# A change to a kernel

A Trainium2 kernel in raw Bass. Each change is traced through the code before it is run; then its result is given, and at the end why.

## The inputs

From the reference program:

~~~python
D_MODEL = 2048
BATCH = 1
SEQ = 256
DEPTH = 2
HEAD_DIM = 128
D_MIX = D_MODEL
A_VDIM = 2 * HEAD_DIM
A_HEADS = (D_MIX // 2) // A_VDIM
B_HEADS = (D_MIX // 4) // HEAD_DIM
C_HEADS = (D_MIX // 4) // HEAD_DIM
IDX_HEADS = 16
IDX_DIM = 128
D_FF = 4 * D_MODEL
N_BUCKETS = 32
MAX_DISTANCE = 128
N_BIAS_HEADS = A_HEADS + C_HEADS
TOPK_CAP = 256
Q_BLOCK = 128
ALPHA = (2 * DEPTH) ** 0.25
INIT_BETA = (8 * DEPTH) ** -0.25
LN_EPS = 1e-5
RMS_EPS = 1e-5
NEG_INF = -1e30
SPLIT_SIZES = [
    A_HEADS * 2 * HEAD_DIM,
    A_HEADS * 2 * HEAD_DIM,
    A_HEADS * A_VDIM,
    B_HEADS * HEAD_DIM,
    B_HEADS * HEAD_DIM,
    B_HEADS * HEAD_DIM,
    C_HEADS * HEAD_DIM,
    C_HEADS * HEAD_DIM,
    C_HEADS * HEAD_DIM,
    IDX_HEADS * IDX_DIM,
    IDX_DIM,
    IDX_HEADS,
]
N_IN = sum(SPLIT_SIZES)
SPLIT_POINTS = [int(v) for v in np.cumsum(SPLIT_SIZES)[:-1]]
kernel_name = 'hybrid_diff_stickbreak_dsa_deepnorm'
_drawn_inputs = setup_inputs
def setup_inputs(seed: int = 0) -> dict:
    key = jax.random.key(seed)
    ks = jax.random.split(key, 16)
    f32 = jnp.float32
    x = jax.random.normal(ks[0], (BATCH, SEQ, D_MODEL), f32)
    w_in = jax.random.normal(ks[1], (DEPTH, D_MODEL, N_IN), f32) * D_MODEL ** -0.5
    w_out = jax.random.normal(ks[2], (DEPTH, D_MIX, D_MODEL), f32) * (D_MIX ** -0.5 * INIT_BETA)
    lam_vecs = jax.random.normal(ks[3], (DEPTH, 4, HEAD_DIM), f32) * 0.1
    a_norm_g = 1.0 + 0.02 * jax.random.normal(ks[4], (DEPTH, A_VDIM), f32)
    b_norm_g = 1.0 + 0.02 * jax.random.normal(ks[5], (DEPTH, B_HEADS * HEAD_DIM), f32)
    c_norm_g = 1.0 + 0.02 * jax.random.normal(ks[6], (DEPTH, C_HEADS * HEAD_DIM), f32)
    idx_k_norm_g = 1.0 + 0.02 * jax.random.normal(ks[7], (DEPTH, IDX_DIM), f32)
    idx_k_norm_b = 0.02 * jax.random.normal(ks[8], (DEPTH, IDX_DIM), f32)
    ln1_g = 1.0 + 0.02 * jax.random.normal(ks[9], (DEPTH, D_MODEL), f32)
    ln1_b = 0.02 * jax.random.normal(ks[10], (DEPTH, D_MODEL), f32)
    w_up = jax.random.normal(ks[11], (DEPTH, D_MODEL, D_FF), f32) * D_MODEL ** -0.5
    w_down = jax.random.normal(ks[12], (DEPTH, D_FF, D_MODEL), f32) * (D_FF ** -0.5 * INIT_BETA)
    ln2_g = 1.0 + 0.02 * jax.random.normal(ks[13], (DEPTH, D_MODEL), f32)
    ln2_b = 0.02 * jax.random.normal(ks[14], (DEPTH, D_MODEL), f32)
    rel_bias = 0.2 * jax.random.normal(ks[15], (N_BUCKETS, N_BIAS_HEADS), f32)
    return {'x': x, 'w_in': w_in, 'w_out': w_out, 'lam_vecs': lam_vecs,
            'a_norm_g': a_norm_g, 'b_norm_g': b_norm_g, 'c_norm_g': c_norm_g,
            'idx_k_norm_g': idx_k_norm_g, 'idx_k_norm_b': idx_k_norm_b,
            'ln1_g': ln1_g, 'ln1_b': ln1_b, 'w_up': w_up, 'w_down': w_down,
            'ln2_g': ln2_g, 'ln2_b': ln2_b, 'rel_bias': rel_bias}
def setup_inputs(seed=0):
    import zlib
    import numpy as np
    out = dict(_drawn_inputs(seed))
    spreads = {}
    factors = {'a_norm_g': 7.092, 'b_norm_g': 7.67, 'c_norm_g': 6.163, 'idx_k_norm_b': 2.836}
    for name, (base, spread) in spreads.items():
        noise = np.random.default_rng([zlib.crc32(name.encode()), seed]).standard_normal(out[name].shape)
        drawn = base * np.exp(spread * noise) if base else spread * noise
        out[name] = __import__('jax').numpy.asarray(drawn.astype(out[name].dtype))
    for name, factor in factors.items():
        out[name] = (out[name] * factor).astype(out[name].dtype)
    return out
~~~

## The kernel

This version passes the check below. Parts that the changes do not touch are left out, as marked.

~~~python
import math
from contextlib import ExitStack
import concourse.bass as bass
import numpy as np
from concourse import mybir
F32 = mybir.dt.float32
F32R = mybir.dt.float32r
ALU = mybir.AluOpType
ACT = mybir.ActivationFunctionType
AX_X = mybir.AxisListType.X
P = 128
LN_EPS = 1e-5
RMS_EPS = 1e-5
NEG_INF = -1e30
TAKEN = -3e38
N_BUCKETS = 32
MAX_DISTANCE = 128
IDX_HEADS = 16
TOPK_CAP = 256
COLS = 512
PAIR = 2
RING = 4
ACT_STEPS_L = 21
DVE_STEPS_L = 152
WARM = 22
AHEAD = 2
def bucket_of(dist):
    half = N_BUCKETS // 2
    if dist < half:
        return max(dist, 0)
    f = np.float32
    large = half + int(f(np.log(f(dist) / f(half))) / f(math.log(MAX_DISTANCE / half)) * f(N_BUCKETS - half))
    return min(large, N_BUCKETS - 1)
def build(nc, x, w_in, w_out, lam_vecs, a_norm_g, b_norm_g, c_norm_g, idx_k_norm_g, idx_k_norm_b,
          ln1_g, ln1_b, w_up, w_down, ln2_g, ln2_b, rel_bias, out):
    _, SEQ, D = x.shape
    DEPTH, _, N_IN = w_in.shape
    D_FF = w_up.shape[2]
    HD = lam_vecs.shape[2]
    N_BIAS = rel_bias.shape[1]
    A_HEADS = D // 2 // (2 * HD)
    TOP_K = min(TOPK_CAP, SEQ // 4)
    SCALE = HD ** -0.5
    IDX_SCALE = IDX_HEADS ** -0.5 * HD ** -0.5
    ALPHA = (2 * DEPTH) ** 0.25
    LAM_INIT = [0.8 - 0.6 * math.exp(-0.3 * layer) for layer in range(DEPTH)]
    KT = D // P
    UNITS = KT // PAIR
    TT = SEQ // P
    HC = COLS // P
    LOAD = 4
    LOADS = KT // LOAD
# ... lines 53 to 55 left out
    A_Q, A_K, A_V, B_Q, B_K, B_V, C_Q, C_K, C_V, I_Q, I_K, I_W, END = at_
    assert END == N_IN
    KW = END - I_K
    GROUPS = [("C", C_Q, C_K, C_V), ("A", A_Q, A_K, A_V),
              ("A", A_Q + COLS, A_K + COLS, A_V + COLS), ("B", B_Q, B_K, B_V)]
    MIX_ROWS = [3 * D // 4 // P, 0, D // 4 // P, D // 2 // P]
    IDX_CHUNKS = IDX_HEADS // HC
    PROJ = [("token", I_K, KW)] + [("feature", I_Q + i * COLS, COLS) for i in range(IDX_CHUNKS)]
    FIRST = len(PROJ)
    for _, q0, k0, v0 in GROUPS:
        PROJ += [("feature", q0, COLS), ("feature", k0, COLS), ("token", v0, COLS)]
    N_PROJ = len(PROJ)
    N_OUT = D // COLS
    OUT0 = N_PROJ
    MLP0 = OUT0 + N_OUT
    QUARTERS = D_FF // D
    UPS = D // COLS
    Q_CHUNKS = UPS + N_OUT
    CHUNKS = MLP0 + QUARTERS * Q_CHUNKS
    KIND = [k for k, _, _ in PROJ] + ["token"] * N_OUT + ["feature"] * UPS + ["token"] * N_OUT + ["feature"]
    WIDTH = [w for _, _, w in PROJ] + [COLS] * (len(KIND) - N_PROJ)
# ... lines 77 to 85 left out
    U_Q = [USES[MLP0 + Q_CHUNKS][b] - USES[MLP0][b] for b in range(HC)]
    U_L = [USES[MLP0][b] + QUARTERS * U_Q[b] for b in range(HC)]
    assert BANKS[MLP0 + Q_CHUNKS] == BANKS[MLP0]
    FEATS = [sum(1 for k in KIND[:c] if k == "feature") for c in range(len(KIND))]
    F_Q, F_L = UPS, FEATS[MLP0] + QUARTERS * UPS
    UNIT_L, UNIT_Q = CHUNKS * UNITS, Q_CHUNKS * UNITS
    FREE_L, FREE_Q = CHUNKS * (UNITS - 1), Q_CHUNKS * (UNITS - 1)
    G = len(GROUPS)
    B_L = G * TT + QUARTERS * KT
    B_Q_ = KT
    T_L = 2 * TT * LOADS
    H_T = TT * LOADS
    N_SOFT = (G - 1) * TT
    with ExitStack() as ctx:
        def sb(name, shape, dt=F32):
            return ctx.enter_context(nc.sbuf_tensor(name, shape, dt))
        def sem(name):
            return ctx.enter_context(nc.semaphore(name))
# ... lines 104 to 142 left out
        pw = ctx.enter_context(nc.psum_tensor("pw", [P, HC, COLS], F32))
        pa = ctx.enter_context(nc.psum_tensor("pa", [P, HC, COLS], F32))
        skew = nc.dram_tensor("skew", [P * N_BIAS, 3 * P], F32, kind="Internal").ap()
        g_a, g_b, g_c = gains[:, 0:2 * HD], gains[:, 256:768], gains[:, 768:1280]
        g_ik, b_ik = gains[:, 1280:1408], gains[:, 1408:1536]
        s_all = work[:, 0:1536]
# ... lines 149 to 151 left out
        mid = work[:, 1536:3072]
# ... lines 153 to 182 left out
        idx_relu = sem("idx_relu")
        idx_added = sem("idx_added")
        scores_ps = sem("scores_ps")
        logits_ready = sem("logits_ready")
        exp_done = sem("exp_done")
        diff_ready = sem("diff_ready")
        pt_ps = sem("pt_ps")
        pt_sb = sem("pt_sb")
        z_ps = sem("z_ps")
        z_sb = sem("z_sb")
        log1p_done = sem("log1p_done")
        keep_ready = sem("keep_ready")
        after_ps = sem("after_ps")
        log_a = sem("log_a")
        a_exp = sem("a_exp")
        a_masked = sem("a_masked")
        o_ps = sem("o_ps")
        rows_scaled = sem("rows_scaled")
        rms_seed = sem("rms_seed")
# ... lines 202 to 217 left out
        dve_step = sem("dve_step")
        act_step = sem("act_step")
        stored = sem("stored")
        passed = sem("passed")
        N_CONSTS = 4
        class Now:
            def __init__(self):
                self.layer, self.quarter = 0, 0
            def value(self, n, per_layer, per_quarter=0):
                v = self.layer * per_layer
                if per_quarter and not (isinstance(self.quarter, int) and self.quarter == 0):
                    v = v + self.quarter * per_quarter
                return v + n
        class Steps:
            def __init__(self, eng, now, semaphore, per_layer):
                self.eng, self.now, self.sem, self.per_layer = eng, now, semaphore, per_layer
                self.n = self.setup = 0
            def did(self, ins):
                ins.then_inc(self.sem, 1)
                self.n += 1
            def wait(self):
                self.eng.wait_ge(self.sem, self.setup + self.now.value(self.n, self.per_layer))
        def apart(eng):
            eng.sem_inc(passed, 1)
# ... lines 242 to 244 left out
        def _(sp):
# ... lines 246 to 250 left out
            def load(c, s, src):
                sp.wait_ge(lo_ready, now.value(c * UNITS + LOAD // PAIR * (s + 1), UNIT_L, UNIT_Q))
                apart(sp)
                nc.sync.dma_start(raw[:, LOAD * s:LOAD * (s + 1), 0:WIDTH[c]], src).then_inc(landed[s], 16)
# ... lines 255 to 287 left out
            def mask(dst, cols, compare, base, mult, step_, fill, init):
                nonlocal n_step
                nc.gpsimd.memset(dst, init).then_inc(pool_step, 1)
                n_step += 1
                pool.wait_ge(pool_step, n_step)
                return nc.gpsimd.affine_select(out=dst, in_=dst, compare_op=compare, fill=fill, base=base,
                                               pattern=[[step_, cols]], channel_multiplier=mult)
# ... lines 295 to 324 left out
            def load_ln(g, b):
                for dst, src in ((ln_g, g), (ln_b, b)):
                    nc.gpsimd.dma_start(dst, src[bass.ds(now.layer, 1), :].broadcast_to([P, D])).then_inc(ln_landed, 16)
            def scale_y(n):
                pool.wait_ge(xt_ps, now.value(n * H_T, T_L))
                apart(pool)
                nc.gpsimd.tensor_scalar(y[:], y[:], ALPHA, 1.0, ALU.mult, ALU.mult).then_inc(y_scaled, 1)
            def add_offset(norm, tiles):
                for j in range(LOADS):
                    cols = slice(j * COLS, (j + 1) * COLS)
                    for t in tiles:
                        pool.wait_ge(gained, now.value((norm - 1) * H_T + TT * j + t + 1, T_L))
                        apart(pool)
                        nc.gpsimd.tensor_tensor(y[:, t, cols], y[:, t, cols], ln_b[:, cols], ALU.add).then_inc(x_ready[t], 1)
# ... lines 339 to 354 left out
        def _(pe):
# ... lines 356 to 395 left out
            def turn_x(norm, j):
                for t in range(TT):
                    n = TT * j + t
                    pe.wait_ge(x_ready[t], now.value(norm * LOADS + j + 1, 2 * LOADS))
                    if n >= HC:
                        pe.wait_ge(a_ready, now.value(norm * H_T + n - HC + 1, T_L))
                    for i in range(HC):
                        last = nc.tensor.transpose(pa[:, n % HC, i * P:(i + 1) * P],
                                                   y[:, t, (HC * j + i) * P:(HC * j + i + 1) * P], ident[:])
                    last.then_inc(xt_ps, 1)
            def keep_warm():
                for _ in range(WARM):
                    nc.tensor.matmul(pa[:, HC - 1, 0:P], ident[:], ident[:], start=True, stop=True)
            def taken(c):
                b = BANKS[c][-1]
                pe.wait_ge(bank_free[b], now.value(USES[c][b] + 2, U_L[b]))
            def turn_k_idx():
                pe.wait_ge(kidx_ready, now.value(1, 1))
                for t in range(TT):
                    last = nc.tensor.transpose(pa[:, 3, t * P:(t + 1) * P], ikw[:, t, 0:HD], ident[:])
                last.then_inc(kidx_ps, 1)
            def row_products(keys, done):
                for h in range(HC):
                    last = nc.tensor.matmul(pa[:, 0, h * P:(h + 1) * P], q_t[:, h, 0:P], keys(h)[:, 0:P], start=True, stop=True)
                last.then_inc(done, 1)
                for h in range(HC):
                    last = nc.tensor.matmul(pa[:, 1 + h // 2, h % 2 * SEQ:(h % 2 + 1) * SEQ], q_t[:, h, P:SEQ], keys(h),
                                            start=True, stop=True)
                last.then_inc(done, 1)
            def index_logits(i):
                taken(1 + i)
                if i == 0:
                    pe.wait_ge(kidx_sb, now.value(1, 1))
                else:
                    pe.wait_ge(idx_relu, now.value(TT * i, TT * IDX_CHUNKS))
                row_products(lambda h: k_idx_t[:], idx_ps)
# ... lines 432 to 447 left out
            def log_after():
                pe.wait_ge(keep_ready, now.value(1, 1))
                keep1 = top[:, 1024:1536].rearrange("p (h t) -> p h t", h=HC)
                for b in range(2):
                    nc.tensor.matmul(pa[:, b, :], later[:], top[:, b * COLS:(b + 1) * COLS], start=True, stop=False)
                    nc.tensor.matmul(pa[:, b, :].rearrange("p (h t) -> p h t", h=2)[:, :, P:SEQ], ones[:],
                                     keep1[:, 2 * b:2 * b + 2, :], start=False, stop=True)
                nc.tensor.matmul(pa[:, 2, :], later[:], top[:, 1024:1536], start=True, stop=True).then_inc(after_ps, 1)
            def turn_probs(g):
                heads = HC if GROUPS[g][0] == "C" else 2
                for t in range(TT):
                    if GROUPS[g][0] == "C":
                        pe.wait_ge(exp_done, now.value(TT * g + t + 1, N_SOFT))
                        src = (S0, S1)[t]
                    else:
                        pe.wait_ge(diff_ready, now.value(TT * (g - 1) + t + 1, 2 * TT))
                        src = (pd0, pd1)[t]
                    for i in range(heads * (t + 1)):
                        h, kt = divmod(i, t + 1)
                        last = nc.tensor.transpose(pa[:, t + i // HC, i % HC * P:(i % HC + 1) * P],
                                                   src[:, h, kt * P:(kt + 1) * P], ident[:])
                    last.then_inc(pt_ps, 1)
            def attend(g):
                kind = GROUPS[g][0]
                heads, width = (2, 2 * HD) if kind == "A" else (HC, HD)
                taken(FIRST + 3 * g + 2)
                if kind == "B":
                    pe.wait_ge(a_masked, now.value(1, 1))
                    a0 = mid[:, 0:1024].rearrange("p (h t) -> p h t", h=HC)
                    a1 = mid[:, 1024:1536].rearrange("p (h t) -> p h t", h=HC)
                for t in range(TT):
                    if kind != "B":
                        pe.wait_ge(pt_sb, now.value(TT * g + t + 1, N_SOFT))
                    for h in range(heads):
                        for kt in range(t + 1):
                            if kind == "B":
                                p_t = a0[:, h, t * P:(t + 1) * P] if kt == 0 else a1[:, h, :]
                            else:
                                o = heads * P * t + (h * (t + 1) + kt) * P
                                p_t = mid[:, o:o + P]
                            last = nc.tensor.matmul(pa[:, t, h * width:(h + 1) * width], p_t,
                                                    v_r[:, kt, h * width:(h + 1) * width], start=(kt == 0), stop=(kt == t))
                    last.then_inc(o_ps, 1)
            def turn_rows(g):
                for t in range(TT):
                    pe.wait_ge(rows_ready, now.value(TT * g + t + 1, TT * G))
                    for i in range(HC):
                        last = nc.tensor.transpose(pa[:, 2 + t, i * P:(i + 1) * P], rows[:, t, i * P:(i + 1) * P], ident[:])
                    last.then_inc(ot_ps, 1)
            with pe.Fori(0, DEPTH) as layer:
# ... lines 498 to 500 left out
                for c in range(MLP0):
                    for u in range(UNITS):
# ... lines 503 to 516 left out
                        for g in range(G):
                            v = FIRST + 3 * g + 2
                            kind = GROUPS[g][0]
                            if (c, u) == (v, 1):
                                scores(g)
                            if kind == "B" and (c, u) == (v, 6):
                                log_after()
                            if kind != "B" and (c, u) == (v + 1, 0):
                                turn_probs(g)
                            if (c, u) == (v + 1, 2):
                                attend(g)
                            if (c, u) == (v + 1, 5):
                                turn_rows(g)
                def mlp(first_quarter):
                    for j in range(Q_CHUNKS):
                        for u in range(UNITS):
                            if j < UPS:
                                if first_quarter and j == 0 and u % 2 == 0:
                                    pe.wait_ge(a_ready, now.value(H_T + u + 2, T_L))
                                feature_unit(MLP0 + j, u)
                                if first_quarter and j == 0 and u < 2:
                                    turn_x(1, u + 2)
                                continue
                            if j == UPS:
                                pe.wait_ge(b_ready, now.value(G * TT + PAIR * (u + 1), B_L, B_Q_))
                            token_unit(MLP0 + j, u, act_b)
# ... lines 543 to 552 left out
        def _(act):
            now = Now()
            steps = Steps(act, now, act_step, ACT_STEPS_L)
            nc.scalar.preload_act_table_set("natural_log_exp_and_others")
            def split_hi(c, u):
                slot, width = u % RING * PAIR, WIDTH[c]
                if u % (LOAD // PAIR) == 0:
                    act.wait_ge(landed[u * PAIR // LOAD], now.value(16 * (c + 1), 16 * CHUNKS, 16 * Q_CHUNKS))
                if u != RING - 1:
                    n = c * (UNITS - 1) + u + (UNITS - RING if u >= RING else UNITS - RING) + 1 if u < RING \
                        else (c + 1) * (UNITS - 1) + u - RING + 1
                    act.wait_ge(unit_free, now.value(n, FREE_L, FREE_Q))
                else:
                    b = BANKS[c - 1 if c > 0 else MLP0 + Q_CHUNKS - 1][-1]
                    act.wait_ge(bank_full[b], now.value(USES[c][b] + 1, U_L[b], U_Q[b]))
                nc.scalar.activation(w_hi[:, slot:slot + PAIR, 0:width], raw[:, PAIR * u:PAIR * (u + 1), 0:width], ACT.Copy) \
                    .then_inc(hi_ready, 1)
            def copy_halves(c):
                for n, b in enumerate(BANKS[c]):
                    act.wait_ge(bank_full[b], now.value(USES[c][b] + 2, U_L[b], U_Q[b]))
                    nc.scalar.activation(half[:, n, :], pw[:, b, SEQ:2 * SEQ], ACT.Copy).then_inc(half_copied, 1)
            def hidden_hi(c):
                for n in range(HC):
                    act.wait_ge(hid_ready, now.value(HC * (c - MLP0) + n + 1, HC * UPS * QUARTERS, HC * UPS))
                    nc.scalar.activation(act_b[:, HC * (c - MLP0) + n, 0, :], hidden[:, n, :], ACT.Copy).then_inc(b_hi, 1)
            def take_x(norm, j):
                for t in range(TT):
                    n = TT * j + t
                    act.wait_ge(xt_ps, now.value(norm * H_T + n + 1, T_L))
                    nc.scalar.activation(act_a[:, HC * j:HC * (j + 1), 0, t * P:(t + 1) * P],
                                         pa[:, n % HC, :].rearrange("p (i t) -> p i t", i=HC), ACT.Copy).then_inc(a_hi, 1)
            def power(src, n, scale):
                steps.did(nc.scalar.activation(seed_ln[:, 0:n], src, ACT.Ln, bias=eps[:], scale=scale))
                steps.wait()
                return nc.scalar.activation(seed[:, 0:n], seed_ln[:, 0:n], ACT.Exp, scale=-0.5)
            def index_relu(i):
                for t in range(TT):
                    act.wait_ge(idx_ps, now.value(TT * i + t + 1, TT * IDX_CHUNKS))
                    if i > 0:
                        act.wait_ge(idx_added, now.value(TT * (i - 1) + t + 1, TT * IDX_CHUNKS))
                    lo, hi = (0, 1) if t == 0 else (1, 3)
                    nc.scalar.activation(s_all[:, lo * COLS:hi * COLS], pa[:, lo:hi, :].rearrange("p b n -> p (b n)"), ACT.Relu) \
                        .then_inc(idx_relu, 1)
            def exps(g, t):
                act.wait_ge(logits_ready, now.value(TT * g + t + 1, N_SOFT))
                s = (S0, S1)[t]
                for h in range(HC):
                    last = nc.scalar.activation(s[:, h, :], s[:, h, :], ACT.Exp, bias=neg_max[:, t, h:h + 1],
                                                accum_out=denom[:, t, h:h + 1])
                last.then_inc(exp_done, 1)
            def copy_probs(g):
                heads = HC if GROUPS[g][0] == "C" else 2
                for t in range(TT):
                    act.wait_ge(pt_ps, now.value(TT * g + t + 1, N_SOFT))
                    n = heads * P * (t + 1)
                    o = heads * P * t
                    nc.scalar.activation(mid[:, o:o + n], pa[:, t:HC, :].rearrange("p b n -> p (b n)")[:, 0:n], ACT.Copy) \
                        .then_inc(pt_sb, 1)
            def stick_abs():
                act.wait_ge(z_ps, now.value(1, 1))
                nc.scalar.activation(s_all, pa[:, 0:3, :].rearrange("p b n -> p (b n)"), ACT.Copy, scale=SCALE).then_inc(z_sb, 1)
                act.wait_ge(z_sb, now.value(1, 1))
                steps.did(nc.scalar.activation(mid, s_all, ACT.Abs))
            def stick_log1p():
                steps.wait()
                steps.did(nc.scalar.activation(mid, mid, ACT.Exp, scale=-1.0))
                steps.wait()
                nc.scalar.activation(mid, mid, ACT.Ln, bias=1.0).then_inc(log1p_done, 1)
            def stick_exp():
                act.wait_ge(log_a, now.value(1, 1))
                nc.scalar.activation(mid, mid, ACT.Exp).then_inc(a_exp, 1)
            def square_sums(g):
                kind = GROUPS[g][0]
                for t in range(TT):
                    act.wait_ge(o_ps, now.value(TT * g + t + 1, TT * G))
                    if kind == "C":
                        act.wait_ge(rows_scaled, now.value(t + 1, TT))
                    for h in range(2 if kind == "A" else 1):
                        w = COLS // 2 if kind == "A" else COLS
                        src = (rows if kind == "C" else pa)[:, t, h * w:(h + 1) * w]
                        steps.did(nc.scalar.activation(junk[:, t * COLS + h * w:t * COLS + (h + 1) * w], src, ACT.Square,
                                                       accum_out=sumsq[:, 2 * t + h:2 * t + h + 1]))
                steps.wait()
                if kind == "A":
                    power(sumsq[:, 0:4], 4, 1.0 / (2 * HD)).then_inc(rms_seed, 1)
                else:
                    power(sumsq[:, 0:4:2], 2, 1.0 / COLS).then_inc(rms_seed, 1)
            def take_rows(g):
                for t in range(TT):
                    act.wait_ge(ot_ps, now.value(TT * g + t + 1, TT * G))
                    nc.scalar.activation(act_b[:, HC * g:HC * (g + 1), 0, t * P:(t + 1) * P],
                                         pa[:, 2 + t, :].rearrange("p (i t) -> p i t", i=HC), ACT.Copy).then_inc(b_hi, 1)
            def norm_seed(n):
                act.wait_ge(var_ready, now.value(n + 1, 3))
                power(mv[:, :, 1], TT, 1.0).then_inc(ln_seed, 1)
            def centre(norm, j):
                act.wait_ge(rstd_ready, now.value(norm, 2))
                for t in range(TT):
                    piece = y[:, t, j * COLS:(j + 1) * COLS]
                    nc.scalar.activation(piece, piece, ACT.Identity, bias=nmr[:, t:t + 1], scale=rstd[:, t:t + 1]) \
                        .then_inc(centred, 1)
            for j in range(LOADS // 2, LOADS):
                nc.scalar.dma_start(y[:, :, j * COLS:(j + 1) * COLS], x_v[:, :, j * COLS:(j + 1) * COLS]).then_inc(x_landed[j], 16)
            with act.Fori(0, DEPTH) as layer:
# ... lines 657 to 661 left out
                for c in range(MLP0):
                    for u in range(UNITS):
# ... lines 664 to 670 left out
                        if (c, u) == (2, 0):
                            act.wait_ge(kidx_ps, now.value(1, 1))
                            nc.scalar.activation(k_idx_t[:], pa[:, 3, 0:SEQ], ACT.Copy).then_inc(kidx_sb, 1)
                        if (c, u) == (2, 1):
                            act.wait_ge(lam_sum, now.value(1, 1))
                            nc.scalar.activation(lam[:], lam[:], ACT.Exp).then_inc(lam_exp, 1)
                        if 2 <= c < 2 + IDX_CHUNKS and u == 5:
                            if c == 2:
                                act.wait_ge(bias_ready, 1)
                            index_relu(c - 2)
                        for g in range(G):
# ... lines 682 to 685 left out
                                if (c, u) == (v, 7):
                                    exps(g, 1)
                                if (c, u) == (v + 1, 4):
                                    copy_probs(g)
                            else:
                                if (c, u) == (v, 5):
                                    stick_abs()
                                if (c, u) == (v, 6):
                                    stick_log1p()
                                if (c, u) == (v + 1, 2):
                                    stick_exp()
                            if (c, u) == (v + 1, 6):
                                square_sums(g)
                            if (c, u) == (v + 2, 0):
                                take_rows(g)
                for u in range(AHEAD):
                    split_hi(MLP0, u)
                norm_seed(1)
                for j in range(LOADS):
                    centre(1, j)
                    if j > 0:
                        take_x(1, j - 1)
                take_x(1, LOADS - 1)
                def mlp(last_quarter):
                    for j in range(Q_CHUNKS):
                        c = MLP0 + j
                        for u in range(AHEAD, UNITS):
                            split_hi(c, u)
                        if not (last_quarter and j == Q_CHUNKS - 1):
                            for u in range(AHEAD):
                                split_hi(c + 1, u)
                        if j < UPS:
                            copy_halves(c)
                            hidden_hi(c)
                with act.Fori(0, QUARTERS - 1) as quarter:
                    now.quarter = quarter
                    mlp(False)
                now.quarter = QUARTERS - 1
                mlp(True)
# ... lines 725 to 730 left out
        def _(dve):
            now = Now()
            steps = Steps(dve, now, dve_step, DVE_STEPS_L)
            V = nc.vector
            def did(ins):
                steps.did(ins)
            dve.sem_inc(lo_ready, UNITS)
            for b in range(HC):
                dve.sem_inc(bank_free[b], 1)
            def split_lo(c, u):
                slot, width = u % RING * PAIR, WIDTH[c]
                dve.wait_ge(hi_ready, now.value(c * UNITS + u + 1, UNIT_L, UNIT_Q))
                V.tensor_tensor(w_lo[:, slot:slot + PAIR, 0:width], raw[:, PAIR * u:PAIR * (u + 1), 0:width],
                                w_hi[:, slot:slot + PAIR, 0:width].bitcast(F32), ALU.subtract).then_inc(lo_ready, 1)
            def full(c, b):
                dve.wait_ge(bank_full[b], now.value(USES[c][b] + 2, U_L[b], U_Q[b]))
            def add_halves(c, dst):
                for n, b in enumerate(BANKS[c]):
                    dve.wait_ge(half_copied, now.value(HC * FEATS[c] + n + 1, HC * F_L, HC * F_Q))
                    V.tensor_tensor(dst[:, n, :], pw[:, b, 0:SEQ], half[:, n, :], ALU.add).then_inc(bank_free[b], 1)
            def take_values(c):
                for t in range(TT):
                    full(c, BANKS[c][t])
                    V.tensor_copy(v_r[:, t, :], pw[:, BANKS[c][t], :]).then_inc(bank_free[BANKS[c][t]], 1)
            def take_hidden(c):
                for n, b in enumerate(BANKS[c]):
                    dve.wait_ge(half_copied, now.value(HC * FEATS[c] + n + 1, HC * F_L, HC * F_Q))
                    V.tensor_tensor(hidden[:, n, :], pw[:, b, 0:SEQ], half[:, n, :], ALU.add).then_inc(bank_free[b], 1)
                    dve.wait_ge(bank_free[b], now.value(USES[c][b] + 2, U_L[b], U_Q[b]))
                    V.scalar_tensor_tensor(out=hidden[:, n, :], in0=hidden[:, n, :], scalar=0.0, in1=hidden[:, n, :],
                                           op0=ALU.max, op1=ALU.mult).then_inc(hid_ready, 1)
                for n in range(HC):
                    k = HC * (c - MLP0) + n
                    dve.wait_ge(b_hi, now.value(G * TT + k + 1, B_L, B_Q_))
                    V.tensor_tensor(act_b[:, k, 1, :], hidden[:, n, :], act_b[:, k, 0, :].bitcast(F32), ALU.subtract) \
                        .then_inc(b_ready, 1)
            def add_to_y(c, n, with_stats):
                for t in range(TT):
                    b = BANKS[c][t]
                    full(c, b)
                    piece = y[:, t, n * COLS:(n + 1) * COLS]
                    V.tensor_tensor(piece, piece, pw[:, b, :], ALU.add).then_inc(bank_free[b], 1)
                    if with_stats:
                        dve.wait_ge(bank_free[b], now.value(USES[c][b] + 2, U_L[b], U_Q[b]))
                        did(V.bn_stats(stats[:, t, n, :], piece))
            def take_x_lo(norm, j):
                for t in range(TT):
                    n = TT * j + t
                    dve.wait_ge(a_hi, now.value(norm * H_T + n + 1, T_L))
                    V.tensor_tensor(act_a[:, HC * j:HC * (j + 1), 1, t * P:(t + 1) * P],
                                    pa[:, n % HC, :].rearrange("p (i t) -> p i t", i=HC),
                                    act_a[:, HC * j:HC * (j + 1), 0, t * P:(t + 1) * P].bitcast(F32), ALU.subtract) \
                        .then_inc(a_ready, 1)
            def refine(src, n, scale, eps_value):
                did(V.tensor_scalar(var[:, 0:n], src, scale, eps_value, ALU.mult, ALU.add))
                did(V.tensor_tensor(step[:, 0:n], seed[:, 0:n], seed[:, 0:n], ALU.mult))
                steps.wait()
                did(V.tensor_tensor(step[:, 0:n], step[:, 0:n], var[:, 0:n], ALU.mult))
                steps.wait()
                did(V.tensor_scalar(step[:, 0:n], step[:, 0:n], -0.5, 1.5, ALU.mult, ALU.add))
                steps.wait()
                did(V.tensor_tensor(rstd[:, 0:n], step[:, 0:n], seed[:, 0:n], ALU.mult))
                steps.wait()
            def aggregate(norm):
                steps.wait()
                apart(dve)
                for t in range(TT):
                    last = V.bn_aggr(mv[:, t, :], stats[:, t, :, :].rearrange("p a b -> p (a b)"))
                last.then_inc(var_ready, 1)
                dve.wait_ge(ln_seed, now.value(norm + 1, 3))
                refine(mv[:, :, 1], TT, 1.0, LN_EPS)
                V.scalar_tensor_tensor(out=nmr[:], in0=mv[:, :, 0], scalar=-1.0, in1=rstd[:, 0:TT],
                                       op0=ALU.mult, op1=ALU.mult).then_inc(rstd_ready, 1)
                dve.wait_ge(ln_landed, now.value(32 * norm, 64))
            def gain(norm, j):
                cols = slice(j * COLS, (j + 1) * COLS)
                for t in range(TT):
                    dve.wait_ge(centred, now.value((norm - 1) * H_T + TT * j + t + 1, T_L))
                    V.tensor_tensor(y[:, t, cols], y[:, t, cols], ln_g[:, cols], ALU.mult).then_inc(gained, 1)
                    if norm == 2 and t == 1:
                        dve.wait_ge(gained, now.value((norm - 1) * H_T + TT * j + t + 1, T_L))
                        V.tensor_tensor(y[:, t, cols], y[:, t, cols], ln_b[:, cols], ALU.add).then_inc(x_ready[t], 1)
            def lambda_sums():
                dve.wait_ge(lam_landed, now.value(16, 16))
                did(V.tensor_tensor(lam_products, lam_pairs[:, :, 0, :], lam_pairs[:, :, 1, :], ALU.mult))
                steps.wait()
                V.tensor_reduce(lam[:], lam_products, AX_X, ALU.add).then_inc(lam_sum, 1)
            def lambda_value():
                dve.wait_ge(lam_exp, now.value(1, 1))
                did(V.tensor_scalar(neg_lam[:], lam[:, 1:2], lam[:, 0:1], neg_init[:, bass.ds(now.layer, 1)],
                                    ALU.subtract, ALU.add))
            def take_ikw():
                for t in range(TT):
                    full(0, BANKS[0][t])
                    V.tensor_copy(ikw[:, t, :], pw[:, BANKS[0][t], 0:KW]).then_inc(bank_free[BANKS[0][t]], 1)
                    dve.wait_ge(bank_free[BANKS[0][t]], now.value(USES[0][BANKS[0][t]] + 2, U_L[BANKS[0][t]]))
                    did(V.bn_stats(stats[:, t, 0, :], ikw[:, t, 0:HD]))
                steps.wait()
                apart(dve)
                for t in range(TT):
                    last = V.bn_aggr(mv[:, t, :], stats[:, t, 0, :])
                last.then_inc(var_ready, 1)
# ... lines 833 to 865 left out
            def top_k_round():
                for t in range(TT):
                    did(V.max(best[:, t, :], score_t[t]))
                steps.wait()
                apart(dve)
                for t in range(TT):
                    did(V.match_replace(score_t[t], best[:, t, :], score_t[t], TAKEN))
                steps.wait()
            def penalty():
                did(V.tensor_scalar(score[:], score[:], TAKEN / 2, NEG_INF, ALU.is_gt, ALU.mult))
                steps.wait()
            def logits(g, t):
                kind = GROUPS[g][0]
# ... lines 879 to 884 left out
                if kind == "C":
                    did(V.scalar_tensor_tensor(out=s, in0=ps, scalar=SCALE, in1=bias[:, A_HEADS:A_HEADS + HC, first:SEQ],
                                               op0=ALU.mult, op1=ALU.add))
                    steps.wait()
                    did(V.tensor_tensor(s, s, score_t[t].unsqueeze(1).broadcast_to([P, HC, n]), ALU.add))
                else:
                    for h in range(2):
                        did(V.scalar_tensor_tensor(
                            out=s[:, 2 * h:2 * h + 2, :], in0=ps[:, 2 * h:2 * h + 2, :], scalar=SCALE,
                            in1=bias[:, 2 * (g - 1) + h:2 * (g - 1) + h + 1, first:SEQ].broadcast_to([P, 2, n]),
                            op0=ALU.mult, op1=ALU.add))
                steps.wait()
                V.tensor_reduce(neg_max[:, t, :], s, AX_X, ALU.max, negate=True).then_inc(logits_ready, 1)
            def difference(g, t):
                dve.wait_ge(exp_done, now.value(TT * g + t + 1, N_SOFT))
                did(V.reciprocal(r_den[:, t, :], denom[:, t, :]))
                steps.wait()
                did(V.tensor_scalar(r_den[:, t, 1:HC:2], r_den[:, t, 1:HC:2], neg_lam[:], None, ALU.mult))
                s, pd = (S0, S1)[t], (pd0, pd1)[t]
                for h in range(2):
                    did(V.tensor_scalar(pd[:, h, :], s[:, 2 * h, :], r_den[:, t, 2 * h:2 * h + 1], None, ALU.mult))
                steps.wait()
                for h in range(2):
                    last = V.scalar_tensor_tensor(out=pd[:, h, :], in0=s[:, 2 * h + 1, :], scalar=r_den[:, t, 2 * h + 1:2 * h + 2],
                                                  in1=pd[:, h, :], op0=ALU.mult, op1=ALU.add)
                last.then_inc(diff_ready, 1)
            def scale_rows(g):
                did(V.reciprocal(r_den[:].rearrange("p t h -> p (t h)"), denom[:].rearrange("p t h -> p (t h)")))
                steps.wait()
                for t in range(TT):
                    dve.wait_ge(o_ps, now.value(TT * g + t + 1, TT * G))
                    V.tensor_tensor(rows[:, t, :].rearrange("p (h d) -> p h d", h=HC),
                                    pa[:, t, :].rearrange("p (h d) -> p h d", h=HC),
                                    r_den[:, t, :].unsqueeze(2).broadcast_to([P, HC, HD]), ALU.mult).then_inc(rows_scaled, 1)
            def finish_rows(g):
                kind = GROUPS[g][0]
                dve.wait_ge(rms_seed, now.value(g + 1, G))
                if kind == "A":
                    refine(sumsq[:, 0:4], 4, 1.0 / (2 * HD), RMS_EPS)
                    did(V.tensor_scalar(rstd[:, 0:4], rstd[:, 0:4], one_less[:, bass.ds(now.layer, 1)], None, ALU.mult))
                    steps.wait()
                else:
                    refine(sumsq[:, 0:4:2], 2, 1.0 / COLS, RMS_EPS)
                for t in range(TT):
                    parts = 2 if kind == "A" else 1
                    w = COLS // parts
                    for h in range(parts):
                        src = (rows if kind == "C" else pa)[:, t, h * w:(h + 1) * w]
                        gain = {"A": g_a, "B": g_b, "C": g_c}[kind]
                        last = V.scalar_tensor_tensor(out=rows[:, t, h * w:(h + 1) * w], in0=src,
                                                      scalar=rstd[:, parts * t + h:parts * t + h + 1], in1=gain,
                                                      op0=ALU.mult, op1=ALU.mult)
                    last.then_inc(rows_ready, 1)
            def take_rows_lo(g):
                for t in range(TT):
                    dve.wait_ge(b_hi, now.value(TT * g + t + 1, B_L))
                    V.tensor_tensor(act_b[:, HC * g:HC * (g + 1), 1, t * P:(t + 1) * P],
                                    pa[:, 2 + t, :].rearrange("p (i t) -> p i t", i=HC),
                                    act_b[:, HC * g:HC * (g + 1), 0, t * P:(t + 1) * P].bitcast(F32), ALU.subtract) \
                        .then_inc(b_ready, 1)
            diag0 = slice(0, P)
            def stick_logs():
                dve.wait_ge(log1p_done, now.value(1, 1))
                did(V.scalar_tensor_tensor(out=top, in0=s_all, scalar=0.0, in1=mid, op0=ALU.max, op1=ALU.add))
                did(V.scalar_tensor_tensor(out=mid, in0=s_all, scalar=0.0, in1=mid, op0=ALU.min, op1=ALU.subtract))
                steps.wait()
                mask_later(top).then_inc(keep_ready, 1)
            def mask_later(buf):
                d0 = buf[:, 0:1024].rearrange("p (h t) -> p h t", h=HC)[:, :, diag0]
                d1 = buf[:, 1024:1536].rearrange("p (h t) -> p h t", h=HC)
                m = below[:].unsqueeze(1).broadcast_to([P, HC, P])
                did(V.tensor_tensor(d0, d0, m, ALU.mult))
                return V.tensor_tensor(d1, d1, m, ALU.mult)
            def stick_log_a():
                dve.wait_ge(after_ps, now.value(1, 1))
                V.tensor_tensor(mid, mid, pa[:, 0:3, :].rearrange("p b n -> p (b n)"), ALU.subtract).then_inc(log_a, 1)
            def stick_mask():
                dve.wait_ge(a_exp, now.value(1, 1))
                mask_later(mid).then_inc(a_masked, 1)
            setup = 0
            def setup_did(ins):
                nonlocal setup
                ins.then_inc(dve_step, 1)
                setup += 1
                dve.wait_ge(dve_step, setup)
# ... lines 970 to 974 left out
            steps.setup = setup
            dve.wait_ge(consts, N_CONSTS)
            with dve.Fori(0, DEPTH) as layer:
                now.layer = layer
                for c in range(MLP0):
                    for u in range(UNITS):
                        if c == 0 and u < LOADS:
                            take_x_lo(0, u)
                        split_lo(c, u)
                        if u == AHEAD - 1 and c > 0:
                            if c == 1:
                                take_ikw()
                            elif KIND[c - 1] == "feature":
                                first = FIRST <= c - 1 and (c - 1 - FIRST) % 3 == 1
                                add_halves(c - 1, k_t if first else q_t)
                            elif c - 1 < OUT0:
                                take_values(c - 1)
                            else:
                                if c - 1 == OUT0:
# ... lines 994 to 1008 left out
                        for g in range(G):
# ... lines 1010 to 1015 left out
                                    logits(g, 1)
                            if kind == "A":
                                if (c, u) == (v, 7):
                                    difference(g, 0)
                                if (c, u) == (v + 1, 0):
                                    difference(g, 1)
                            if kind == "C" and (c, u) == (v + 1, 6):
                                scale_rows(g)
                            if kind == "B":
                                if (c, u) == (v, 7):
                                    stick_logs()
                                if (c, u) == (v + 1, 2):
                                    stick_log_a()
                                if (c, u) == (v + 1, 3):
                                    stick_mask()
                            if (c, u) == (v + 1, 7):
                                finish_rows(g)
                            if (c, u) == (v + 2, 0):
                                take_rows_lo(g)
                for u in range(AHEAD):
                    split_lo(MLP0, u)
                add_to_y(MLP0 - 1, N_OUT - 1, True)
                aggregate(1)
                for j in range(LOADS):
                    gain(1, j)
                    if j > 0:
                        take_x_lo(1, j - 1)
                take_x_lo(1, LOADS - 1)
                def mlp(last_quarter):
                    for j in range(Q_CHUNKS):
                        c = MLP0 + j
                        for u in range(AHEAD, UNITS):
                            split_lo(c, u)
                        if not (last_quarter and j == Q_CHUNKS - 1):
                            for u in range(AHEAD):
                                split_lo(c + 1, u)
                        if j < UPS:
                            take_hidden(c)
                        else:
                            if j == UPS:
                                dve.wait_ge(y_scaled, now.value(2, 2))
                            add_to_y(c, j - UPS, last_quarter)
                with dve.Fori(0, QUARTERS - 1) as quarter:
                    now.quarter = quarter
# ... lines 1060 to 1067 left out
_INS = ['x', 'w_in', 'w_out', 'lam_vecs', 'a_norm_g', 'b_norm_g', 'c_norm_g', 'idx_k_norm_g', 'idx_k_norm_b',
        'ln1_g', 'ln1_b', 'w_up', 'w_down', 'ln2_g', 'ln2_b', 'rel_bias']
def kernel(**inputs):
# ... lines 1071 to 1076 left out
    for name in _INS:
        a = _np.ascontiguousarray(inputs[name])
        arrays[f"in_{name}_dram"] = a
        args.append(nc.dram_tensor(f"in_{name}_dram", a.shape, _mybir.dt.from_np(a.dtype), kind="ExternalInput").ap())
    shape = inputs['x'].shape
    args.append(nc.dram_tensor("out_0_dram", shape, _mybir.dt.from_np(_np.dtype('float32')), kind="ExternalOutput").ap())
# ... lines 1083 to 1086 left out
~~~

## The check

Each version is built for the chip and then run in the instruction-level simulator with its race detector on. The run must end, and the outputs must be finite and agree with the reference within bounds. A version can fail by a data race, a semaphore race, a deadlock, NaN or inf, wrong values, a read of memory that it has not written, or a refusal by the build. The simulator fills memory that was never written with NaN and refuses most reads of bytes that still belong to an earlier tile.

## Change 1, to the kernel above

~~~diff
--- before.py
+++ after.py
@@ -21,7 +21,8 @@
 PAIR = 2
 RING = 4
 ACT_STEPS_L = 21
-DVE_STEPS_L = 152
+DVE_STEPS_L = 153
+AHEAD_Q = 3
 WARM = 22
 AHEAD = 2
 def bucket_of(dist):
@@ -189,7 +190,6 @@
         pt_ps = sem("pt_ps")
         pt_sb = sem("pt_sb")
         z_ps = sem("z_ps")
-        z_sb = sem("z_sb")
         log1p_done = sem("log1p_done")
         keep_ready = sem("keep_ready")
         after_ps = sem("after_ps")
@@ -525,7 +525,7 @@
                                 turn_probs(g)
                             if (c, u) == (v + 1, 2):
                                 attend(g)
-                            if (c, u) == (v + 1, 5):
+                            if (c, u) == (v + 1, 4):
                                 turn_rows(g)
                 def mlp(first_quarter):
                     for j in range(Q_CHUNKS):
@@ -610,9 +610,7 @@
                         .then_inc(pt_sb, 1)
             def stick_abs():
                 act.wait_ge(z_ps, now.value(1, 1))
-                nc.scalar.activation(s_all, pa[:, 0:3, :].rearrange("p b n -> p (b n)"), ACT.Copy, scale=SCALE).then_inc(z_sb, 1)
-                act.wait_ge(z_sb, now.value(1, 1))
-                steps.did(nc.scalar.activation(mid, s_all, ACT.Abs))
+                steps.did(nc.scalar.activation(mid, pa[:, 0:3, :].rearrange("p b n -> p (b n)"), ACT.Abs, scale=SCALE))
             def stick_log1p():
                 steps.wait()
                 steps.did(nc.scalar.activation(mid, mid, ACT.Exp, scale=-1.0))
@@ -692,7 +690,7 @@
                                     stick_abs()
                                 if (c, u) == (v, 6):
                                     stick_log1p()
-                                if (c, u) == (v + 1, 2):
+                                if (c, u) == (v + 1, 1):
                                     stick_exp()
                             if (c, u) == (v + 1, 6):
                                 square_sums(g)
@@ -705,14 +703,15 @@
                     centre(1, j)
                     if j > 0:
                         take_x(1, j - 1)
+                split_hi(MLP0, AHEAD)
                 take_x(1, LOADS - 1)
                 def mlp(last_quarter):
                     for j in range(Q_CHUNKS):
                         c = MLP0 + j
-                        for u in range(AHEAD, UNITS):
+                        for u in range(AHEAD_Q if j == 0 else AHEAD, UNITS):
                             split_hi(c, u)
                         if not (last_quarter and j == Q_CHUNKS - 1):
-                            for u in range(AHEAD):
+                            for u in range(AHEAD_Q if j == Q_CHUNKS - 1 else AHEAD):
                                 split_hi(c + 1, u)
                         if j < UPS:
                             copy_halves(c)
@@ -943,8 +942,12 @@
                                     act_b[:, HC * g:HC * (g + 1), 0, t * P:(t + 1) * P].bitcast(F32), ALU.subtract) \
                         .then_inc(b_ready, 1)
             diag0 = slice(0, P)
+            def stick_scale():
+                dve.wait_ge(z_ps, now.value(1, 1))
+                did(V.tensor_scalar(s_all, pa[:, 0:3, :].rearrange("p b n -> p (b n)"), SCALE, None, ALU.mult))
             def stick_logs():
                 dve.wait_ge(log1p_done, now.value(1, 1))
+                steps.wait()
                 did(V.scalar_tensor_tensor(out=top, in0=s_all, scalar=0.0, in1=mid, op0=ALU.max, op1=ALU.add))
                 did(V.scalar_tensor_tensor(out=mid, in0=s_all, scalar=0.0, in1=mid, op0=ALU.min, op1=ALU.subtract))
                 steps.wait()
@@ -981,6 +984,8 @@
                         if c == 0 and u < LOADS:
                             take_x_lo(0, u)
                         split_lo(c, u)
+                        if (c, u) == (OUT0, 1):
+                            stick_log_a()
                         if u == AHEAD - 1 and c > 0:
                             if c == 1:
                                 take_ikw()
@@ -1022,13 +1027,13 @@
                             if kind == "C" and (c, u) == (v + 1, 6):
                                 scale_rows(g)
                             if kind == "B":
+                                if (c, u) == (v, 5):
+                                    stick_scale()
                                 if (c, u) == (v, 7):
                                     stick_logs()
                                 if (c, u) == (v + 1, 2):
-                                    stick_log_a()
-                                if (c, u) == (v + 1, 3):
                                     stick_mask()
-                            if (c, u) == (v + 1, 7):
+                            if (c, u) == (v + 1, 6):
                                 finish_rows(g)
                             if (c, u) == (v + 2, 0):
                                 take_rows_lo(g)
@@ -1040,14 +1045,15 @@
                     gain(1, j)
                     if j > 0:
                         take_x_lo(1, j - 1)
+                split_lo(MLP0, AHEAD)
                 take_x_lo(1, LOADS - 1)
                 def mlp(last_quarter):
                     for j in range(Q_CHUNKS):
                         c = MLP0 + j
-                        for u in range(AHEAD, UNITS):
+                        for u in range(AHEAD_Q if j == 0 else AHEAD, UNITS):
                             split_lo(c, u)
                         if not (last_quarter and j == Q_CHUNKS - 1):
-                            for u in range(AHEAD):
+                            for u in range(AHEAD_Q if j == Q_CHUNKS - 1 else AHEAD):
                                 split_lo(c + 1, u)
                         if j < UPS:
                             take_hidden(c)
~~~

### Trace

1. The hunks in order:
   - `DVE_STEPS_L` goes 152 to 153, and `AHEAD_Q = 3` is new.
   - Semaphore `z_sb` is removed.
   - PE `turn_rows` moves from (v+1,5) to (v+1,4); it writes `pa` banks 2 and 3.
   - ACT `stick_abs` reads `pa` banks 0 to 2 directly and writes `mid`.
   - ACT `stick_exp` moves to (v+1,1).
   - ACT gains `split_hi(MLP0, 2)`, and its MLP ranges use 3 at quarter edges.
   - New DVE `stick_scale` reads `pa` banks 0 to 2 and writes `s_all`; `stick_logs` gains `steps.wait()`.
   - DVE `stick_log_a` moves to (OUT0,1), `stick_mask` to (v+1,2), `stick_scale` sits at (v,5), and `finish_rows` moves to (v+1,6).
   - DVE gains `split_lo(MLP0, 2)` and matching MLP ranges.

2. Is the step count right? `stick_scale` adds one `did` per layer, so 152+1 = 153. On ACT the Copy that vanished incremented `z_sb`, not `act_step`. The Abs is still one `did`, so `ACT_STEPS_L = 21` holds.

3. Does a wait vanish with `z_sb`? It ordered the ACT Copy into `s_all` before the Abs that read it. The Abs now reads `pa`, ordered by `act.wait_ge(z_ps, now.value(1, 1))`. The reader of `s_all`, `stick_logs`, now has `steps.wait()` behind the DVE write. That wait closes the read after write on DVE, which the Trainium skill's Vector page says the pipeline drain does not make safe.

4. Does `stick_scale` overwrite live bytes of `s_all`? Group 2's readers on DVE end with `diff_ready`. PE waits for that in `turn_probs(2)`, long before `scores(3)`, which leads to `z_ps`. The body of `scores` is omitted, but PE program order places it later. `stick_scale` waits on `z_ps`, so those reads are behind it. `mid` was last read by `attend(2)`, also earlier on PE.

5. Are the operands legal? `tensor_scalar` takes one fp32 PSUM input of 1536 elements and writes SBUF. Abs with a positive `SCALE` gives |SCALE*z|, and its output is SBUF. Neither can make NaN from finite scores.

6. Can PE overwrite `pa` before both readers end? `log_after` waits on `keep_ready`. That follows `stick_logs`, which waits on `log1p_done` (behind the Abs, through ACT's `steps.wait()`) and on its own steps (behind `stick_scale`). PE is held off both reads.

7. How do the two new reads stand to each other? ACT at (v,5) has `act.wait_ge(z_ps, now.value(1, 1))`, then reads `pa[:, 0:3, :]`. DVE at (v,5) has `dve.wait_ge(z_ps, now.value(1, 1))`, then reads `pa[:, 0:3, :]`. Both cover 128 partitions and the same three banks. Could another edge separate them? `split_lo(v,5)` waits for `hi_ready` of unit 5, which ACT raises before the Abs, so it leaves the Abs free to run. The next edge from ACT to DVE is `hi_ready` of unit 6 at the earliest, after `stick_scale`. From DVE to ACT, no printed wait before the Abs needs `stick_scale`: the step is seen only by DVE's own `steps.wait()`. The reads are therefore unordered.

8. Would they overlap in time? The ACT read of 1536 elements takes about 186+0.833*1536 = 1465 ns. Once `hi_ready` for unit 5 arrives, DVE first subtracts 2*512 = 1024 fp32 elements, about (1024+151)/0.96 = 1224 ns. If `z_ps` is already up, DVE enters the banks before ACT has left them. If `z_ps` is late, both start on it together. The Trainium skill's PSUM page says two engines on one bank and quadrant collide even when both only read, and that colliding readers mostly get wrong data. In the earlier code only ACT read the `z_ps` scores from these banks, and DVE took `s_all` from SBUF.

9. Does the moved stick chain deadlock? Group B has v = N_PROJ-1, so v+1 = OUT0. DVE at (OUT0,1) waits on `after_ps`. PE raises it at (v,6) after `keep_ready`, which DVE raises at (v,7), and unit 7's slot needs only unit 3 freed. DVE then raises `log_a`, ACT at (OUT0,1) raises `a_exp`, DVE at (OUT0,2) raises `a_masked`, and PE attends at (OUT0,2). `take_values` follows `stick_log_a` in the same trip and still precedes `attend`'s `taken`. The chain advances.

10. Does the `turn_rows`/`finish_rows` move deadlock? PE at (v+1,4) waits on `rows_ready`, which DVE now raises at u=6. `split_hi(v+1,6)` needs the old slot 4:6 occupant, unit 2, freed, and PE is past it. ACT's `square_sums` at u=6 needs `o_ps` from u=2. For C, `scale_rows` is printed before `finish_rows` in the trip. Banks 2 and 3 held `turn_probs` output, already copied out before `pt_sb`; for B, bank 2's reader finished before `a_masked`. `keep_warm` writes bank 3, but its call site is omitted and cannot be judged.

11. Do the MLP splits stay in sequence? Before the first quarter, units 0 and 1 and now 2 are split. At j=0 the range is 3..7. A middle chunk pre-splits 0,1 and then runs 2..7. The last chunk of a quarter pre-splits 0,1,2 of `c + 1`, and the next quarter starts at 3. The last quarter pre-splits nothing. For u=2 the value is c*7+7, meaning unit 6 of the previous chunk is free, which does not depend on that chunk's `add_to_y`. `landed[1]` at 16*(c+1) needs the prior chunk's units 0 to 3 done in `lo_ready`, already true. ACT and DVE both place the extra unit before the last `take_x`, so `hi_ready` and `lo_ready` keep their order.

12. Weighing: counts, slots and the moved handshakes close. The finding left is the simultaneous use of `pa` banks 0 to 2 by ACT and DVE, released by the same `z_ps`, with no edge between them and timings that overlap. It is met at group B of layer 0. The forecast is a PSUM bank conflict; the doubt is whether the detector counts two reads as one, since nothing else printed breaks.

Verdict before the run: it fails with a data race (chance of passing: 36 in 100).

### Result

The version failed with a data race.

~~~text
PsumBankConflict: PSUM bank conflict (core 0): Activation READ(pa) and the earlier DVE READ(pa) both use PSUM bank 4, partitions 0-31, and nothing orders them: the earlier instruction is DVE instruction #367 and engine Activation is only synchronized with DVE instructions through #362.
Prior Instruction I-10608 : DVE TensorScalarPtr wait:S[z_ps]>=R[DVE_tmp_9487] out=[dt.float32@work_set:[[4608, 128], [1, 1536]]] in=[dt.float32@pa_set:[[2048, 128], [1, 1536]], 0.08838834764831845] op0=AluOpType.mult reverse0=False op1=AluOpType.bypass reverse1=False apply_transpose=False is_tensor_scalar_addr=False is_scalar_tensor_tensor=False is_tensor_tensor_scan=False negate_second_output=False  update:S[dve_step]++1
Current Instruction I-8145 : ACT Activation wait:S[z_ps]>=R[Activation_tmp_7305] out=[dt.float32@work_set+1536:[[4608, 128], [1, 1536]]] in=[dt.float32@pa_set:[[2048, 128], [1, 1536]], 0, 0.08838834764831845, 0] func=ActivationFunctionType.Abs  update:S[act_step]++1
~~~

## Trying a fix

Steps 7 and 8 found this fault. The message's earlier DVE `TensorScalarPtr`, instruction #367, is `stick_scale`; its Activation is the `Abs`. Both wait only on `z_ps` and read `pa` bank 4, partitions 0-31, while Activation is synchronized with DVE only through #362. One read needs an edge to the other.

~~~diff
--- before.py
+++ after.py
@@ -21,5 +21,5 @@
 PAIR = 2
 RING = 4
-ACT_STEPS_L = 21
+ACT_STEPS_L = 20
 DVE_STEPS_L = 153
 AHEAD_Q = 3
@@ -191,4 +191,5 @@
         pt_sb = sem("pt_sb")
         z_ps = sem("z_ps")
+        z_read = sem("z_read")
         log1p_done = sem("log1p_done")
         keep_ready = sem("keep_ready")
@@ -611,7 +612,7 @@
             def stick_abs():
                 act.wait_ge(z_ps, now.value(1, 1))
-                steps.did(nc.scalar.activation(mid, pa[:, 0:3, :].rearrange("p b n -> p (b n)"), ACT.Abs, scale=SCALE))
+                nc.scalar.activation(mid, pa[:, 0:3, :].rearrange("p b n -> p (b n)"), ACT.Abs, scale=SCALE).then_inc(z_read, 1)
             def stick_log1p():
-                steps.wait()
+                act.wait_ge(z_read, now.value(1, 1))
                 steps.did(nc.scalar.activation(mid, mid, ACT.Exp, scale=-1.0))
                 steps.wait()
@@ -945,4 +946,5 @@
             def stick_scale():
                 dve.wait_ge(z_ps, now.value(1, 1))
+                dve.wait_ge(z_read, now.value(1, 1))
                 did(V.tensor_scalar(s_all, pa[:, 0:3, :].rearrange("p b n -> p (b n)"), SCALE, None, ALU.mult))
             def stick_logs():
~~~

`z_read` rises when `Abs` completes, so `stick_scale` enters the banks afterwards, and `stick_log1p` still waits for `mid`. `Abs` no longer counts in `act_step`, hence 20; `DVE_STEPS_L` stays 153. `Abs` needs nothing from the waiting `stick_scale`, so no cycle appears. One semaphore replaces the removed `z_sb`. The remaining risk is a fault in the moved handshakes, chiefly `turn_rows` against the unprinted `keep_warm` call, which this stop may have hidden. Chance of passing: 79 in 100.

The patched version passed the check.

The pass confirms that the edge from `Abs` to `stick_scale` removes the reported conflict, and the check reports no second fault behind it. This is a real cure: the two reads can no longer overlap. The kept `dve.wait_ge(z_ps, now.value(1, 1))` is implied by it and adds nothing. The feared clash with `keep_warm` did not appear. That no cycle forms rested partly on left-out ACT lines. A simulator pass settles nothing about the chip.

## Why change 1 failed

The rule that decides the case is on the Trainium skill's PSUM page and in the message: two engines on one bank and quadrant must be ordered, even when both only read. In the passing kernel only ACT read the `z_ps` scores from `pa`; DVE took them from `s_all` behind `log1p_done`. A chip would be harmed if the reads overlapped: that page measures a collision error and mostly wrong data.

The trace in hindsight. The forecast was right. Step 7 decided it, by searching for an edge in each direction between the two reads and finding none. Its claim that ACT raises `hi_ready` of unit 5 before the `Abs` rests on left-out ACT lines; the message settles that no edge orders the two reads. Step 8 supplied the hardware rule; its 1465 ns and 1224 ns recompute correctly. Its overlap timing rests on where ACT calls `split_hi` in the mixing chunks, which is left out, and the message lists DVE as the earlier reader.

Step 11 is false in "The last quarter pre-splits nothing". The guard is `not (last_quarter and j == Q_CHUNKS - 1)`, so only its final chunk skips; the seven chunks before it pre-split two units each. The conclusion there is unaffected. Step 10 is also false in "Banks 2 and 3 held `turn_probs` output": `turn_probs` writes `pa[:, t + i // HC, ...]`, which reaches bank 2 at most (for C, at t = 1) and never bank 3. Its conclusion for bank 2 stands.

Step 4 leans on left-out lines for `scores` and the `S0`, `S1` views. The doubt in step 12 about two reads is settled: the checker reports them. The patched version passed with the moved handshakes and the extra MLP splits in place, so steps 9 to 11 reached conclusions that the run bears out.

To carry over. When a change makes a second engine read a PSUM result directly, check for a completion wait between the two readers; a shared wait on the producer's semaphore does not order them, and two reads of one bank and quadrant already conflict.
